# A change to a kernel

A Trainium2 kernel in Tile for eight cores. Each change is traced through the code before it is run; then its result is given, and at the end why.

## The inputs

From the reference program:

~~~python
D_MODEL = 2048
BATCH = 1
SEQ = 512
DEPTH = 1
DIFF_HEADS = 8
DIFF_D = 64
NSA_HEADS = 8
NSA_KV = 2
NSA_GROUP = NSA_HEADS // NSA_KV
NSA_DK = 128
NSA_DV = 128
CMP_LEN = 32
CMP_STRIDE = 16
CMP_HIDDEN = 256
SLC_LEN = 64
SLC_TOPK = 16
WINDOW = 512
N_BUCKETS = 32
MAX_DISTANCE = 128
D_FF = 5632
CONV_W = 3
Q_BLOCK = 128
EPS = 1e-6
NEG = -1e30
FORCE = 1e30
TINY = 1e-30
DIFF_QK = DIFF_HEADS * 2 * DIFF_D
DIFF_V = DIFF_HEADS * 2 * DIFF_D
NSA_Q = NSA_HEADS * NSA_DK
NSA_K = NSA_KV * NSA_DK
NSA_V = NSA_KV * NSA_DV
N_GATES = NSA_HEADS * 3
SPLIT_SIZES = (DIFF_QK, DIFF_QK, DIFF_V, NSA_Q, NSA_K, NSA_V, NSA_K, NSA_V, NSA_K, NSA_V, N_GATES)
IN_COLS = 2 * DIFF_QK + DIFF_V + NSA_Q + 3 * (NSA_K + NSA_V) + N_GATES
MIX_WIDTH = DIFF_HEADS * 2 * DIFF_D + NSA_HEADS * NSA_DV
kernel_name = 'hybrid_diffattn_nsa_convglu_block'
_drawn_inputs = setup_float32
def setup_float32(seed: int = 0) -> dict:
    key = jax.random.key(0)
    ks = jax.random.split(key, 24)
    f32 = jnp.float32
    def nrm(k, shape, scale):
        return jax.random.normal(k, shape, f32) * scale
    def gain(k, shape):
        return 1.0 + 0.05 * jax.random.normal(k, shape, f32)
    return {
        'x': nrm(ks[0], (BATCH, SEQ, D_MODEL), 1.0),
        'pre_mix_norm': gain(ks[1], (DEPTH, D_MODEL)),
        'w_in': nrm(ks[2], (DEPTH, D_MODEL, IN_COLS), D_MODEL ** -0.5),
        'lambda_q1': nrm(ks[3], (DEPTH, DIFF_D), 0.1),
        'lambda_k1': nrm(ks[4], (DEPTH, DIFF_D), 0.1),
        'lambda_q2': nrm(ks[5], (DEPTH, DIFF_D), 0.1),
        'lambda_k2': nrm(ks[6], (DEPTH, DIFF_D), 0.1),
        'diff_subln': gain(ks[7], (DEPTH, 2 * DIFF_D)),
        'cmp_pos_k': nrm(ks[8], (DEPTH, CMP_LEN, NSA_DK), 0.1),
        'cmp_pos_v': nrm(ks[9], (DEPTH, CMP_LEN, NSA_DV), 0.1),
        'cmp_k_w1': nrm(ks[10], (DEPTH, CMP_LEN * NSA_DK, CMP_HIDDEN), (CMP_LEN * NSA_DK) ** -0.5),
        'cmp_k_w2': nrm(ks[11], (DEPTH, CMP_HIDDEN, NSA_DK), CMP_HIDDEN ** -0.5),
        'cmp_v_w1': nrm(ks[12], (DEPTH, CMP_LEN * NSA_DV, CMP_HIDDEN), (CMP_LEN * NSA_DV) ** -0.5),
        'cmp_v_w2': nrm(ks[13], (DEPTH, CMP_HIDDEN, NSA_DV), CMP_HIDDEN ** -0.5),
        'rel_bias': nrm(ks[14], (N_BUCKETS, DIFF_HEADS + NSA_HEADS), 0.5),
        'w_out': nrm(ks[15], (DEPTH, MIX_WIDTH, D_MODEL), MIX_WIDTH ** -0.5),
        'post_mix_norm': gain(ks[16], (DEPTH, D_MODEL)),
        'pre_ffn_norm': gain(ks[17], (DEPTH, D_MODEL)),
        'w_up': nrm(ks[18], (DEPTH, D_MODEL, 2 * D_FF), D_MODEL ** -0.5),
        'conv_w': nrm(ks[19], (DEPTH, CONV_W, 2 * D_FF), CONV_W ** -0.5),
        'conv_b': nrm(ks[20], (DEPTH, 2 * D_FF), 0.01),
        'w_down': nrm(ks[21], (DEPTH, D_FF, D_MODEL), D_FF ** -0.5),
        'post_ffn_norm': gain(ks[22], (DEPTH, D_MODEL)),
    }
def setup_float32(seed=0):
    import zlib
    import numpy as np
    out = dict(_drawn_inputs(seed))
    spreads = {}
    factors = {'lambda_q2': 8.0, 'cmp_pos_k': 8.0, 'conv_b': 6.92}
    for name, (base, spread) in spreads.items():
        noise = np.random.default_rng([zlib.crc32(name.encode()), seed]).standard_normal(out[name].shape)
        drawn = base * np.exp(spread * noise) if base else spread * noise
        out[name] = __import__('jax').numpy.asarray(drawn.astype(out[name].dtype))
    for name, factor in factors.items():
        out[name] = (out[name] * factor).astype(out[name].dtype)
    return out
def setup_inputs():
    return {k: jnp.asarray(v).astype(jnp.bfloat16) for k, v in setup_float32(0).items()}
~~~

## The kernel

This version passes the check below. Parts that the changes do not touch are left out, as marked.

~~~python
import math
import numpy as np
import ml_dtypes
import concourse.bass as bass
from concourse import mybir
BF = mybir.dt.bfloat16
F32 = mybir.dt.float32
AF = mybir.ActivationFunctionType
OP = mybir.AluOpType
AX = mybir.AxisListType
GROUPS = [list(range(8))]
ALL = ("core_a", "core_b", "hbm")
D = 2048
EPS = 1e-6
TINY = 1e-30
RD = 1.0 / math.sqrt(2048.0)
GC = math.sqrt(2.0 / math.pi)
NEG = -1e30
LAM_INIT = 0.8 - 0.6 * math.exp(-0.0)
class _Sched:
    HOP = 0.12
    def __init__(self, cap):
        self.cap, self.ops = cap, []
    def op(self, eng, dur, fn, r=(), w=(), h=(), rank=0, lat=0.0):
        engs = eng if isinstance(eng, tuple) else (eng,)
        durs = dur if isinstance(dur, tuple) else (dur,) * len(engs)
        self.ops.append(dict(engs=engs, durs=durs, fn=fn, r=r, w=w, h=h, rank=rank, lat=lat, seq=len(self.ops)))
# ... lines 28 to 91 left out
def input_shard_spec():
    return {
        "w_down": (None, None, ALL),
        "w_out": (None, None, ALL),
        "post_mix_norm": (None, ALL),
        "pre_ffn_norm": (None, ALL),
        "post_ffn_norm": (None, ALL),
        "cmp_k_w1": (None, "hbm", None),
        "cmp_v_w1": (None, "hbm", None),
    }
# ... lines 102 to 115 left out
def kernel(tc, ins, outs):
# ... lines 117 to 126 left out
    cmask_d = nc.inline_tensor(np.ascontiguousarray(cm), name="cmask_c")
    def ag(dst, src, pattern, stream):
        with tc.collective(replica_groups=GROUPS, shared_outs=[dst], sems=1, stream=stream) as cc:
            (recv,) = cc.sems
            inc = cc.remote_dma_broadcast_einops(dst, src, remote_sem=recv, repeat=pattern)
            cc.wait_inc(recv, inc, acquire=[dst])
            return cc.last_trigger
    from contextlib import ExitStack
    es = ExitStack()
    with es:
        per = es.enter_context(tc.sbuf_pool(name="per", bufs=1))
        psa = es.enter_context(tc.psum_pool(name="psa", bufs=4))
        psb = es.enter_context(tc.psum_pool(name="psb", bufs=4))
        dram = es.enter_context(tc.tile_pool(name="dram", bufs=1, space=bass.MemoryType.DRAM))
        def bank_a(shape, dt=F32):
            return psa.tile(shape, dt, name="a", tag="a")
        def bank_b(shape, dt=F32):
            return psb.tile(shape, dt, name="b", tag="b")
# ... lines 145 to 149 left out
        ident = per.tile([128, 128], BF, name="ident")
        identf = per.tile([128, 128], F32, name="identf")
        flip = per.tile([128, 128], BF, name="flip")
        onehot = per.tile([33, 640], BF, name="onehot")
        cmask = per.tile([128, 4, 31], F32, name="cmask")
        onesf = per.tile([128, 128], F32, name="onesf")
        mhalf = per.tile([128, 4], F32, name="mhalf")
        wout = per.tile([128, 16, 256], BF, name="wout")
        wu = per.tile([128, 16, 1408], BF, name="wu")
        xres = per.tile([128, 4, 256], BF, name="xres")
        g1b = per.tile([128, 256], BF, name="g1b")
        g2b = per.tile([128, 256], BF, name="g2b")
        g3b = per.tile([128, 256], BF, name="g3b")
        dqT = per.tile([128, 512], BF, name="dqT")
        dkT = per.tile([128, 512], BF, name="dkT")
        nqT = per.tile([128, 512], BF, name="nqT")
        dv = per.tile([128, 4, 128], BF, name="dv")
        gates = per.tile([128, 4, 3], F32, name="gates")
        kvx = [per.tile([128, 8, 256], BF, name="kvx%d" % u) for u in range(2)]
        cxx = per.tile([128, 8, 64], BF, name="cxx")
        w2 = per.tile([128, 2, 2, 128], BF, name="w2")
        bt = [per.tile([128, 512], F32, name="bt%d" % h) for h in range(2)]
        vs = per.tile([128, 4, 128], BF, name="vs")
        vw = per.tile([128, 4, 128], BF, name="vw")
        kcT = per.tile([128, 31], BF, name="kcT")
        vc = per.tile([31, 128], BF, name="vc")
        pcT = per.tile([32, 4, 128], BF, name="pcT")
        ssx = per.tile([128, 4], F32, name="ssx")
        rs = per.tile([128, 4], F32, name="rs")
        rsh = per.tile([128, 4], F32, name="rsh")
        rsb = per.tile([128, 512], F32, name="rsb")
        gcol = per.tile([128, 18], F32, name="gcol")
        convc = per.tile([128, 4, 12], F32, name="convc")
        neglam = per.tile([128, 1], F32, name="neglam")
        coef = per.tile([128, 4, 4], F32, name="coef")
        posT = per.tile([128, 2, 2, 16], F32, name="posT")
        hid = per.tile([128, 2, 2, 31], BF, name="hid")
        pa_ = ExitStack()
        pb_ = ExitStack()
        p1 = pa_.enter_context(tc.sbuf_pool(name="p1", bufs=1))
        p2a = es.enter_context(tc.sbuf_pool(name="p2a", bufs=1, side="right"))
        B = {"x2": p2a.tile([128, 4, 256], F32, name="x2"),
             "mixA": [p2a.tile([128, 8, 2, 128], BF, name="mixA%d" % t) for t in range(4)],
             "stA": [p2a.tile([128, 8, 3], F32, name="stA%d" % t) for t in range(4)]}
        p1b = pb_.enter_context(tc.sbuf_pool(name="p1b", bufs=1, side="right"))
        E = mybir.EngineType
        with tc.manual_schedule(engines={E.PE, E.DVE, E.Activation, E.SP}):
            xr = [p1.tile([128, D], BF, name="xr%d" % t) for t in range(4)]
            wA = p1.tile([128, 16, 256], BF, name="wA")
            wA2 = wu[:, 13:16, :].rearrange("p a b -> p (a b)")[:, 0:4096].rearrange("p (k c) -> p k c", c=256)
            scr2 = p1.tile([128, D], BF, name="scr2")
            scr = p1.tile([128, D], BF, name="scr")
            grow = p1.tile([17, 128], BF, name="grow")
            prow = p1.tile([64, 128], BF, name="prow")
            tabs = p1.tile([33, 2], BF, name="tabs")
            rrow = p1.tile([2, 640], BF, name="rrow")
            hank = [p1b.tile([128, 512], BF, name="hank%d" % h) for h in range(2)]
            lamp = p1b.tile([128, 2, 64], F32, name="lamp")
            dgf = p1.tile([128, 4, 128], F32, name="dgf")
            xT = p1b.tile([128, 16, 512], BF, name="xT")
            wB = p1b.tile([128, 16, 260], BF, name="wB")
            w1 = p1b.tile([128, 16, 256], BF, name="w1")
            exch = p1b.tile([128, 512], BF, name="exch")
            cxo = p1b.tile([128, 64], BF, name="cxo")
            cmpT = p1b.tile([128, 512], BF, name="cmpT")
            blk = p1b.tile([128, 31, 16], BF, name="blk")
            pos_sel = p1b.tile([128, 16], F32, name="pos_sel")
            crow = p1b.tile([11, 4, 128], BF, name="crow")
            lamv = p1b.tile([128, 4, 64], BF, name="lamv")
            lams = p1b.tile([128, 2], F32, name="lams")
            rdram = dram.tile([2, 640], BF, name="rdram")
# ... lines 221 to 226 left out
            def load_w(dst, c0, n, k0, k1, src0):
                nc.sync.dma_start(
                    out=dst[:, k0:k1, c0:c0 + n],
                    in_=w_in[0, k0 * 128:k1 * 128, bass.ds(src0, n)].rearrange("(k p) c -> p k c", p=128))
# ... lines 231 to 274 left out
            def pass1(k0, k1):
                for k in range(k0, k1):
                    for c in range(2):
                        mm_ = nc.tensor.matmul(acc[c][:], wA[:, k, c * 128:(c + 1) * 128], xT[:, k, :], start=k == 0, stop=k == 15)
                    marks.append(mm_)
# ... lines 280 to 301 left out
            for i in list(nc.cur_bb.bb.instructions[n0:]):
                if "DMA" in type(i).__name__.upper():
                    tc.add_manual_dep(i, marks[4].ins.name, mybir.DependencyInfo(mybir.DependencyClass.Sync, mybir.DependencyReason.DATA), reason="paced loads")
                    break
            rd_ = nc.sync.dma_start(out=rdram[:], in_=rrow[:])
        def w1_load(nm):
            for l in range(0, 16, 2):
                nc.sync.dma_start(out=w1[:, l:l + 2, :], in_=ins[nm][0, l * 128:l * 128 + 256, :].rearrange("(l p) h -> p l h", p=128))
# ... lines 310 to 341 left out
        at = es.enter_context(tc.sbuf_pool(name="at", bufs=2, reuse_waits="tile"))
        hpre = at.tile([128, 2, 62], F32, name="hpre", bufs=1)
        hsq = at.tile([128, 2, 62], F32, name="hsq", bufs=1)
        lc = at.tile([128, 4, 31], F32, name="lc", bufs=1)
        cneg = at.tile([128, 4, 31], F32, name="cneg", bufs=1)
        pc = at.tile([128, 4, 32], BF, name="pc", bufs=1)
        cst = at.tile([128, 3, 4], F32, name="cst", bufs=1)
        def kv(i, c0, n):
            u = c0 // 256
            return kvx[u][:].rearrange("p (g i) f -> p g i f", g=2)[:, bass.ds(tgrp, 1), i, c0 - 256 * u:c0 - 256 * u + n].rearrange("p g f -> p (g f)")
        vgrp = vpid // 4
        E = mybir.EngineType
        V, S, T, G = nc.vector, nc.scalar, nc.tensor, nc.gpsimd
        cap = {"a": 4, "b": 4, "pt": 4, "mix": 4, "ods": 2, "dgo": 2, "cv": 4, "yg": 2, "h2": 2, "h2l": 2, "fo": 2, "act": 2, "actA": 2, "fin": 2}
        for m in range(4):
            cap["p%d" % m] = 2
            cap["dg%d" % m] = 2
        sch = _Sched(cap)
        op = sch.op
        C = 0.075 / 128
        st_ = {}
        def pe(n):
            return 0.03 + C * n
        def actt(n, acc=False):
            return 0.06 + 0.00083 * n + (0.095 if acc else 0.0)
        def dvp(n):
            return 0.07 + 0.00105 * n
        def ev_cmp():
            V.tensor_tensor(out=cmpT[:], in0=acc[0][:], in1=rsb[:], op=OP.mult)
        def ev_blk():
            c3 = cmpT[:].rearrange("p (c l) -> p c l", l=16)
            V.tensor_tensor(out=blk[:], in0=c3[:, bass.ds(vpid % 2, 31), :],
                            in1=pos_sel[:].unsqueeze(1).broadcast_to([128, 31, 16]), op=OP.add)
        def ev_kv():
            V.tensor_tensor(out=exch[:], in0=acc[1][:], in1=rsb[:], op=OP.mult)
        def ev_dq(u):
            c = slice(u * 256, u * 256 + 256)
            V.scalar_tensor_tensor(out=dqT[:, c], in0=acc[2][:, c], scalar=0.125, in1=rsb[:, c], op0=OP.mult, op1=OP.mult)
        def ev_dk(u):
            c = slice(u * 256, u * 256 + 256)
            V.tensor_tensor(out=dkT[:, c], in0=acc[3][:, c], in1=rsb[:, c], op=OP.mult)
        def ev_nq(u):
            c = slice(u * 256, u * 256 + 256)
            V.scalar_tensor_tensor(out=nqT[:, c], in0=st_["nqp"][:, c], scalar=128.0 ** -0.5, in1=rsb[:, c], op0=OP.mult, op1=OP.mult)
        op("D", 0.6, ev_cmp, r=("p1",), w=("cmpT",), h=(("a", "acc0"),), rank=-9)
        op("D", 0.6, ev_blk, r=("cmpT",), w=("blk",), rank=-9)
        op("D", 0.6, ev_kv, r=("p1",), w=("exch",), h=(("a", "acc1"),), rank=-8)
        op("G", 0.1, lambda: ag(kvx[0][:], exch[:, 0:256], "R p f -> S p R f", "kv"), r=("exch",), w=(("kvx", 0),), rank=-8, lat=5.5)
        def kv_second():
            trig = ag(kvx[1][:], exch[:, 256:512], "R p f -> S p R f", "kv2")
            tc.add_manual_dep(trig.ins, st_["nq_last"].ins.name, mybir.DependencyInfo(mybir.DependencyClass.Sync, mybir.DependencyReason.DATA), reason="after the loads")
            return trig
        op("G", 0.1, kv_second, r=("exch", ("nq", 0, 12)), w=(("kvx", 1),), rank=-3, lat=5.5)
        def nq(u, k0, k1):
            if u == 0 and k0 == 0:
                st_["nqp"] = bank_a([128, 512])
            c = slice(u * 256, u * 256 + 256)
            for k in range(k0, k1):
                mm = T.matmul(st_["nqp"][:, c], wB[:, k, 0:128], xT[:, k, c], start=k == 0, stop=k == 15)
            if u == 0:
                st_["nq_last"] = mm
        def qk(u, k0, k1):
            if u == 0 and k0 == 0:
                acc.extend([bank_a([128, 512]), bank_a([128, 512])])
            cc = slice(u * 256, u * 256 + 256)
            for k in range(k0, k1):
                for c in range(2):
                    T.matmul(acc[2 + c][:, cc], wA2[:, k, c * 128:(c + 1) * 128], xT[:, k, cc], start=k == 0, stop=k == 15)
# ... lines 410 to 425 left out
        def compress(i):
            if i == 0:
                st_["hp"] = bank_b([128, 2, 32])
            h = i // 2
            for l in range((i % 2) * 8, (i % 2) * 8 + 8):
                T.matmul(st_["hp"][:, h, 0:31], w1[:, l, h * 128:(h + 1) * 128],
                         blk[:, :, l], start=l == 0, stop=l == 15)
# ... lines 433 to 436 left out
        def cx_copy():
            st_["cxo"] = V.tensor_copy(cxo[:, 0:62].rearrange("p (h c) -> p h c", h=2), st_["hp"][:, :, 0:31])
        def wu_load():
            wup = ins["w_up"][0].rearrange("(k p) (a c) -> p k a c", p=128, a=2)
            wuv = wu[:].rearrange("p k (a c) -> p k a c", a=2)
            for a in range(2):
                for k in range(0, 16, 2):
                    nc.sync.dma_start(out=wuv[:, k:k + 2, a, 0:256], in_=wup[:, k:k + 2, a, bass.ds(pid * 704, 256)])
            for a in range(2):
                for k in range(16):
                    nc.sync.dma_start(out=wuv[:, k, a, 256:704], in_=wup[:, k, a, bass.ds(pid * 704 + 256, 448)])
        def late_loads():
            n0 = len(nc.cur_bb.bb.instructions)
            for k0 in range(0, 16, 2):
                nc.sync.dma_start(out=wout[:, k0:k0 + 2, :], in_=ins["w_out"][0, k0 * 128:(k0 + 2) * 128, :].rearrange("(k p) c -> p k c", p=128))
            nc.sync.dma_start(out=xres[:], in_=x[0, :, bass.ds(pid * 256, 256)].rearrange("(t p) c -> p t c", p=128))
            nc.sync.dma_start(out=g1b[:], in_=ins["post_mix_norm"][0:1, :].broadcast_to([128, 256]))
            nc.sync.dma_start(out=g2b[:], in_=ins["pre_ffn_norm"][0:1, :].broadcast_to([128, 256]))
            nc.sync.dma_start(out=g3b[:], in_=ins["post_ffn_norm"][0:1, :].broadcast_to([128, 256]))
            for i in list(nc.cur_bb.bb.instructions[n0:]):
                if "DMA" in type(i).__name__.upper():
                    tc.add_manual_dep(i, st_["cxo"].ins.name, mybir.DependencyInfo(mybir.DependencyClass.Sync, mybir.DependencyReason.DATA), reason="after the exchange starts")
                    break
        op("SP", 0.01, wu_load, r=("late", ("qk", 1, 12)), w=("late2",), rank=-6)
        op("SP", 0.01, late_loads, r=("cxo",), w=("late",), rank=-6)
        op("G", 0.1, lambda: ag(cxx[:], cxo[:], "R p f -> S p R f", "cx"), r=("cxo",), w=("cxx",), rank=-6, lat=5.5)
        def bias(h):
            st_["bt", h] = bank_b([128, 512])
            T.matmul(st_["bt", h][:], flip[:], hank[h][:], start=True, stop=True)
# ... lines 466 to 468 left out
        def lam():
            V.tensor_tensor(out=lamp[:], in0=lamv[:, 0:4:2, :], in1=lamv[:, 1:4:2, :], op=OP.mult)
            V.tensor_reduce(out=lams[:], in_=lamp[:], axis=AX.X, op=OP.add)
        def lam2():
            V.tensor_scalar(out=lams[:, 0:1], in0=lams[:, 0:1], scalar1=LAM_INIT, scalar2=None, op0=OP.add)
            V.tensor_tensor(out=neglam[:], in0=lams[:, 1:2], in1=lams[:, 0:1], op=OP.subtract)
            V.memset(coef[:, :, 0:1], 1.0)
            V.tensor_copy(coef[:, :, 1:2], neglam[:].unsqueeze(1).broadcast_to([128, 4, 1]))
# ... lines 477 to 479 left out
        def conv_consts():
            st_["cvp"] = bank_b([128, 4, 12], BF)
            for j in range(4):
                T.transpose(st_["cvp"][:, j, 0:11], crow[:, j, :], ident[0:11, 0:11])
        op("P", 0.15, conv_consts, r=("p1",), w=("cvp",), h=(("b", "cvp"),), rank=140)
        op("D", 0.12, lambda: V.tensor_copy(convc[:, :, 0:11], st_["cvp"][:, :, 0:11]), r=("cvp",), w=("convc",), h=(("b", "cvp"),), rank=140)
        op("G", 0.6, lambda: G.tensor_scalar(out=cneg[:], in0=cmask[:], scalar1=1.0, scalar2=-NEG, op0=OP.subtract, op1=OP.mult), r=("cmask",), w=("cneg",), rank=-5)
        def dv_mm(t):
            st_["dv", t] = bank_b([128, 132])
            for k in range(16):
                T.matmul(st_["dv", t][:, 0:131], xT[:, k, t * 128:(t + 1) * 128], wB[:, k, 128:259], start=k == 0, stop=k == 15)
        def gate_fin(t):
            V.tensor_scalar(out=gates[:, t, :], in0=gates[:, t, :], scalar1=0.5, scalar2=0.5, op0=OP.mult, op1=OP.add)
            V.tensor_copy(coef[:, t, 2:4], gates[:, t, 1:3])
# ... lines 494 to 498 left out
            op("D", 0.2, lambda t=t: gate_fin(t), r=(("gt", t),), w=(("gate", t),), rank=rk)
        def open_p2():
            pb_.close()
            B["p2"] = p2 = es.enter_context(tc.sbuf_pool(name="p2", bufs=1, side="right", reuse_waits="tile"))
            B["wd"] = wd = p2.tile([128, 8, 5, 256], BF, name="wd")
            B["wdr"] = wdr = p2.tile([128, 4, 256], BF, name="wdr")
            B["h2T"] = p2.tile([128, 16, 514], BF, name="h2T")
            wdn = ins["w_down"][0]
            for R in range(8):
                for i0, i1 in ((0, 2), (2, 4), (4, 5)):
                    nc.sync.dma_start(out=wd[:, R, i0:i1, :], in_=wdn[R * 704 + i0 * 128:R * 704 + i1 * 128, :].rearrange("(i p) c -> p i c", p=128))
            for par, rows in ((0, slice(64, 128)), (1, slice(0, 64))):
                nc.sync.dma_start(out=wdr[rows, :, :], in_=wdn.rearrange("(r e q) c -> q r e c", q=704, e=2)[640:704, :, par])
            G.memset(B["h2T"][:, :, 0:2], 0.0)
        op("SP", 0.01, open_p2, r=tuple(("dvp", t) for t in range(4)) + ("cxx", ("kvx", 0), ("kvx", 1), ("nqT", 0), ("nqT", 1), ("qk", 1, 12), ("bt", 0), ("bt", 1), ("coef", 0), "convc"), w=("P2",), rank=-20)
        def kv_tr(j, u):
            st_["kv", j, u] = bank_b([128, 2, 128], BF)
            for t in range(2):
                T.transpose(st_["kv", j, u][:, t, :], kv(2 * j + 1, u * 256 + t * 128, 128), ident[:])
# ... lines 518 to 524 left out
        def g1():
            c4 = cxx[:].rearrange("p (g a b) f -> p g a b f", g=2, a=2)
            V.tensor_tensor(out=hpre[:], in0=c4[:, bass.ds(vgrp, 1), :, 0, 0:62].rearrange("p g a f -> p (g a) f"),
                            in1=c4[:, bass.ds(vgrp, 1), :, 1, 0:62].rearrange("p g a f -> p (g a) f"), op=OP.add)
            V.tensor_tensor(out=hsq[:], in0=hpre[:], in1=hpre[:], op=OP.mult)
        def g2():
            V.tensor_scalar(out=hsq[:], in0=hsq[:], scalar1=GC * 0.044715, scalar2=GC, op0=OP.mult, op1=OP.add)
            V.tensor_tensor(out=hsq[:], in0=hsq[:], in1=hpre[:], op=OP.mult)
        def g3():
            V.tensor_scalar(out=hsq[:], in0=hsq[:], scalar1=0.5, scalar2=0.5, op0=OP.mult, op1=OP.add)
            V.tensor_tensor(out=hid[:].rearrange("p a h c -> p a (h c)"), in0=hsq[:], in1=hpre[:], op=OP.mult)
# ... lines 536 to 539 left out
        def kc_mm():
            st_["kc"] = bank_b([128, 32])
            for h in range(2):
                T.matmul(st_["kc"][:, 0:31], w2[:, 0, h, :], hid[:, 0, h, :], start=h == 0, stop=h == 1)
        def vc_mm():
            st_["vc"] = bank_b([31, 128])
            for h in range(2):
                T.matmul(st_["vc"][:], hid[:, 1, h, :], w2[:, 1, h, :], start=h == 0, stop=h == 1)
        def lc_mm(u):
            st_["lp", u] = bank_b([128, 4, 32])
            for t in range(2 * u, 2 * u + 2):
                T.matmul(st_["lp", u][:, t, 0:31], nqT[:, t * 128:(t + 1) * 128], kcT[:], start=True, stop=True)
        cnm = at.tile([128, 4], F32, name="cnm", bufs=1)
        def c1(t):
            V.tensor_tensor_reduce(out=lc[:, t, :], in0=st_["lp", t // 2][:, t, 0:31], in1=cneg[:, t, :], scale=-1.0, scalar=3.0e38,
                                   op0=OP.add, op1=OP.min, accum_out=cnm[:, t:t + 1])
        def c3_(t):
            V.tensor_tensor_reduce(out=lc[:, t, :], in0=lc[:, t, :], in1=cmask[:, t, :], scale=1.0, scalar=0.0,
                                   op0=OP.mult, op1=OP.add, accum_out=cst[:, 1, t:t + 1])
        def c4_(t):
            V.tensor_scalar(out=cst[:, 1, t:t + 1], in0=cst[:, 1, t:t + 1], scalar1=TINY, scalar2=None, op0=OP.max)
        def c4b(t):
            V.reciprocal(out=cst[:, 1, t:t + 1], in_=cst[:, 1, t:t + 1])
        def c5(t):
            V.tensor_scalar(out=pc[:, t, 0:31], in0=lc[:, t, :], scalar1=cst[:, 1, t:t + 1], scalar2=gates[:, t, 0:1], op0=OP.mult, op1=OP.mult)
        def pc_tr(t0, t1):
            st_["pc", t0] = bank_b([32, 4, 128], BF)
            for t in range(t0, t1):
                T.transpose(st_["pc", t0][0:31, t, :], pc[:, t, 0:31], ident[:])
# ... lines 569 to 571 left out
        op(("S", "D"), (0.17, 0.2), {"S": lambda: S.copy(vc[:], st_["vc"][:]), "D": lambda: V.tensor_copy(vc[:], st_["vc"][:])},
           r=("vcp",), w=("vc",), h=(("b", "vc"),), rank=0)
# ... lines 574 to 590 left out
        def attention(t):
            nk = (t + 1) * 128
            qs = slice(t * 128, (t + 1) * 128)
            A = {}
            for h in range(2):
                rk = t * 100 + 30 * h
                def scores(h, i):
                    if i == 0:
                        A["lsum", h] = at.tile([128, 2], F32, name="lsum%d" % h, bufs=3)
                        A["nmx", h] = at.tile([128, 2], F32, name="nmx%d" % h, bufs=3)
                        A["cc", h] = at.tile([128, 2], F32, name="cc%d" % h, bufs=3)
                    A["s", h, i] = sp = bank_a([128, 512])
                    if h == 0:
                        rows = slice(i * 64, i * 64 + 64)
                        T.matmul(sp[:, 0:nk], dqT[rows, qs], dkT[rows, 0:nk], start=True, stop=True)
                    else:
                        for c0 in range(0, nk, 256):
                            T.matmul(sp[:, c0:min(nk, c0 + 256)], nqT[:, qs], kv(2 * i, c0, min(nk - c0, 256)), start=True, stop=True)
                def smax(h, i):
                    sp = A["s", h, i]
                    V.tensor_tensor_reduce(out=sp[:, 0:nk], in0=sp[:, 0:nk], in1=bt[h][:, 384 - t * 128:512],
                                           scale=-1.0, scalar=3.0e38, op0=OP.add, op1=OP.min, accum_out=A["nmx", h][:, i:i + 1])
                def sexp(h, i):
                    m = 2 * h + i
                    A["p", m] = p = at.tile([128, 512], BF, name="p%d" % m, bufs=2)
                    S.activation(p[:, 0:nk], A["s", h, i][:, 0:nk], AF.Exp, bias=A["nmx", h][:, i:i + 1], scale=-1.0,
                                 accum_out=A["lsum", h][:, i:i + 1])
                def sdiag(h, i, e):
                    m = 2 * h + i
                    A["dg", m] = d = at.tile([128, 128], BF, name="dg%d" % m, bufs=2)
                    if e == "S":
                        S.activation(d[:], ident[:], AF.Copy, scale=A["cc", h][:, i:i + 1])
                    else:
                        V.tensor_scalar(out=d[:], in0=ident[:], scalar1=A["cc", h][:, i:i + 1], scalar2=None, op0=OP.mult)
# ... lines 625 to 642 left out
            def tr(key, ms):
                A["pp", key] = pp = bank_b([128, 4, 128])
                A["pt", key] = at.tile([128, 4, 128], BF, name="pt", bufs=4)
                for kb in range(t + 1):
                    for i, m in enumerate(ms):
                        T.matmul(pp[:, kb, :], A["p", m][:, kb * 128:(kb + 1) * 128], A["dg", m][:], start=i == 0, stop=i == len(ms) - 1)
            def tr_ev(key, e):
                o, i_ = A["pt", key][:, 0:t + 1, :], A["pp", key][:, 0:t + 1, :]
                S.copy(o, i_) if e == "S" else V.tensor_copy(o, i_)
            for key, ms, rk in (("d", (0, 1), t * 100 + 10), ("s", (2,), t * 100 + 40), ("w", (3,), t * 100 + 41)):
                hh = (("b", "pp", t, key), ("pt", t, key))
                op("P", pe(nk * len(ms)), lambda key=key, ms=ms: tr(key, ms), r=tuple(("x", t, m) for m in ms) + tuple(("dg", t, m) for m in ms),
                   w=(("pp", t, key),), h=hh + tuple(("p%d" % m, t) for m in ms) + tuple(("dg%d" % m, t) for m in ms), rank=rk)
                op(("S", "D"), (actt(nk), dvp(nk)), {e: (lambda key=key, e=e: tr_ev(key, e)) for e in "SD"}, r=(("pp", t, key),), w=(("pt", t, key),), h=hh, rank=rk)
            def pv_d():
                A["od"] = bank_b([128, 128])
                for kb in range(t + 1):
                    T.matmul(A["od"][:], A["pt", "d"][:, kb, :], dv[:, kb, :], start=kb == 0, stop=kb == t)
            def od_sq():
                A["sso"] = at.tile([128, 2], F32, name="sso", bufs=3)
                osq = at.tile([128, 128], BF, name="osq", bufs=1)
                S.activation(osq[:], A["od"][:], AF.Square, accum_out=A["sso"][:, 0:1])
            def od_cp():
                A["ods"] = at.tile([128, 128], BF, name="ods")
                V.tensor_copy(A["ods"][:], A["od"][:])
            def od_g(e):
                A["dgo"] = at.tile([128, 128], BF, name="dgo")
                if e == "S":
                    S.activation(A["dgo"][:], ident[:], AF.Copy, scale=A["sso"][:, 1:2])
                else:
                    V.tensor_scalar(out=A["dgo"][:], in0=ident[:], scalar1=A["sso"][:, 1:2], scalar2=None, op0=OP.mult)
            def od_t():
                A["odt"] = bank_b([128, 128])
                T.matmul(A["odt"][:], A["ods"][:], A["dgo"][:], start=True, stop=True)
            def get_mix():
                if "mix" not in A:
                    A["mix"] = at.tile([128, 2, 128], BF, name="mix", bufs=4)
                return A["mix"]
            rk = t * 100 + 50
            ho = ("b", "od", t)
            op("P", pe(nk), pv_d, r=(("pt", t, "d"),) + tuple(("dv", j) for j in range(t + 1)), w=(("od", t),), h=(ho, ("pt", t, "d")), rank=rk)
            op("S", actt(128, True), od_sq, r=(("od", t),), w=(("sq", t),), h=(ho,), rank=rk)
            op("D", 0.2, od_cp, r=(("od", t),), w=(("ods", t),), h=(ho, ("ods", t)), rank=rk + 1)
            op("D", 0.08, lambda: V.tensor_scalar(out=A["sso"][:, 1:2], in0=A["sso"][:, 0:1], scalar1=1.0 / 128, scalar2=EPS, op0=OP.mult, op1=OP.add),
               r=(("sq", t),), w=(("r1", t),), rank=rk)
            op("G", 0.55, lambda: G.tensor_tensor(out=A["sso"][:, 1:2], in0=A["sso"][:, 1:2], in1=mhalf[:, 0:1], op=OP.pow), r=(("r1", t),), w=(("r2", t),), rank=rk)
            op(("D", "S"), (0.17, 0.3), {e: (lambda e=e: od_g(e)) for e in "SD"}, r=(("r2", t),), w=(("dgo", t),), h=(("dgo", t),), rank=rk)
            op("P", 0.1, od_t, r=(("dgo", t), ("ods", t)), w=(("odt", t),), h=(("b", "odt", t), ("ods", t), ("dgo", t)), rank=rk)
            op("S", 0.25, lambda: S.activation(get_mix()[:, 0, :], A["odt"][:], AF.Copy, scale=gcol[:, 17:18]), r=(("odt", t),), w=(("m0", t),), h=(("b", "odt", t), ("mix", t)), rank=rk)
            def pv_n():
                A["on"] = on = bank_b([128, 128])
                T.matmul(on[:], vc[:], pcT[0:31, t, :], start=True, stop=False)
                for kb in range(t + 1):
                    T.matmul(on[:], vs[:, kb, :], A["pt", "s"][:, kb, :], start=False, stop=False)
                for kb in range(t + 1):
                    T.matmul(on[:], vw[:, kb, :], A["pt", "w"][:, kb, :], start=False, stop=kb == t)
            hn = ("b", "on", t)
            op("P", pe(2 * nk + 128), pv_n, r=(("pt", t, "s"), ("pt", t, "w"), *((("v", j, u) for j in range(2) for u in range(t // 2 + 1))), "vc", ("pcT", t)), w=(("on", t),),
               h=(hn, ("pt", t, "s"), ("pt", t, "w")), rank=rk)
            op(("S", "D"), (actt(128), 0.2), {"S": lambda: S.copy(get_mix()[:, 1, :], A["on"][:]), "D": lambda: V.tensor_copy(get_mix()[:, 1, :], A["on"][:])},
               r=(("on", t),), w=(("m1", t),), h=(hn, ("mix", t)), rank=rk)
            op("G", 0.15, lambda: ag(B["mixA"][t][:], A["mix"][:], "R p j f -> S p R j f", "mix%d" % t), r=(("m0", t), ("m1", t)), w=(("mixA", t),),
               h=(("mix", t),), rank=rk, lat=4.2)
            def out_mm(j):
                if j == 0:
                    A["y"] = bank_b([128, 256])
                for n in range(4 * j, 4 * j + 4):
                    T.matmul(A["y"][:], B["mixA"][t][:, n % 8, n // 8, :], wout[:, n, :], start=n == 0, stop=n == 15)
            def y_sq():
                A["st"] = at.tile([128, 3], F32, name="st", bufs=4)
                sc = at.tile([128, 256], BF, name="sc")
                S.activation(sc[:], A["y"][:], AF.Square, scale=RD, accum_out=A["st"][:, 0:1])
            def y_g():
                A["yg"] = at.tile([128, 256], F32, name="yg")
                V.tensor_tensor(out=A["yg"][:], in0=A["y"][:], in1=g1b[:], op=OP.mult)
            def y_x():
                sc2 = at.tile([128, 256], BF, name="sc2", tag="sc")
                V.tensor_tensor_reduce(out=sc2[:], in0=A["y"][:], in1=xg[:, t, :], scale=2.0 / D, scalar=0.0,
                                       op0=OP.mult, op1=OP.add, accum_out=A["st"][:, 1:2])
            def y_gsq():
                sc = at.tile([128, 256], BF, name="sc")
                S.activation(sc[:], A["yg"][:], AF.Square, scale=RD, accum_out=A["st"][:, 2:3])
            rk = t * 100 + 20
            hy = ("b", "y", t)
            for j in range(4):
                op("P", 0.55 if t == 0 else 0.7, lambda j=j: out_mm(j), r=(("mixA", t),) + ((("y", t, j - 1),) if j else ()), w=(("y", t, j),), h=(hy,), rank=rk)
            op("D", 0.36, y_g, r=(("y", t, 3),), w=(("yg", t),), h=(hy, ("yg", t)), rank=rk)
            op("S", 0.37, y_sq, r=(("y", t, 3),), w=(("q0", t),), h=(hy,), rank=rk)
            op("S", 0.4, y_gsq, r=(("yg", t), ("q0", t)), w=(("q2", t),), h=(("yg", t),), rank=rk)
            op("D", 0.36, y_x, r=(("y", t, 3), ("q0", t), ("xg", t)), w=(("q1", t),), h=(hy,), rank=rk)
            op("G", 0.15, lambda: ag(B["stA"][t][:], A["st"][:], "R p f -> S p R f", "st%d" % t), r=(("q0", t), ("q1", t), ("q2", t)), w=(("stA", t),), rank=rk, lat=3.8)
            def n1():
                A["tot"] = at.tile([128, 4], F32, name="tot", bufs=3)
                A["r12"] = at.tile([128, 2], F32, name="r12", bufs=3)
                sr = at.tile([128, 8], F32, name="sr")
                V.tensor_tensor_reduce(out=sr[:], in0=B["stA"][t][:, :, 0], in1=onesf[:, 0:8], scale=1.0, scalar=EPS, op0=OP.mult, op1=OP.add, accum_out=A["tot"][:, 0:1])
            def na():
                return G.tensor_tensor(out=A["r12"][:, 0:1], in0=A["tot"][:, 0:1], in1=mhalf[:, 0:1], op=OP.pow)
            def nb():
                A["bs"] = at.tile([128, 2], F32, name="bs", bufs=3)
                V.tensor_reduce(out=A["tot"][:, 1:3], in_=B["stA"][t][:, :, 1:3].rearrange("p r f -> p f r"), axis=AX.X, op=OP.add)
                V.reciprocal(out=A["bs"][:, 0:1], in_=A["tot"][:, 0:1])
                V.scalar_tensor_tensor(out=A["bs"][:, 1:2], in0=A["tot"][:, 2:3], scalar=A["bs"][:, 0:1], in1=ssx[:, t:t + 1], op0=OP.mult, op1=OP.add)
            def n5():
                return G.tensor_scalar(out=A["r12"][:, 1:2], in0=A["r12"][:, 0:1], scalar1=A["tot"][:, 1:2], scalar2=A["bs"][:, 1:2], op0=OP.mult, op1=OP.add)
            def nc_():
                return G.tensor_tensor(out=A["r12"][:, 1:2], in0=A["r12"][:, 1:2], in1=mhalf[:, 0:1], op=OP.pow)
            def n8():
                V.scalar_tensor_tensor(out=B["x2"][:, t, :], in0=A["yg"][:], scalar=A["r12"][:, 0:1], in1=xres[:, t, :], op0=OP.mult, op1=OP.add)
            def n9():
                A["h2"] = at.tile([128, 256], BF, name="h2")
                V.scalar_tensor_tensor(out=A["h2"][:], in0=B["x2"][:, t, :], scalar=A["r12"][:, 1:2], in1=g2b[:], op0=OP.mult, op1=OP.mult)
            def n10():
                A["h2p"] = bank_b([128, 2, 128], BF)
                for j in range(2):
                    T.transpose(A["h2p"][:, j, :], A["h2"][:, j * 128:(j + 1) * 128], ident[:])
            def n11():
                A["h2l"] = at.tile([128, 2, 128], BF, name="h2l")
                V.tensor_copy(A["h2l"][:], A["h2p"][:])
# ... lines 762 to 773 left out
        xg = at.tile([128, 4, 256], BF, name="xg", bufs=1)
# ... lines 775 to 778 left out
        acts = [at.tile([128, 6, 128], BF, name="act%d" % i, bufs=1) for i in range(2)]
        for i in range(2):
            G.memset(acts[i][0:64, 5, :], 0.0)
        def ffn(t):
            A = {}
# ... lines 784 to 789 left out
            where[4], where[9], where[10] = ("rst", 0), ("rst", 1), ("rst", 2)
            tags = {"gat": "p0", "upt": "p1", "rst": "p2"}
            def mm(idx):
                A["u", idx] = u = bank_a([128, 130])
                h2T = B["h2T"]
                for k in range(16):
                    if idx < 10:
                        c0 = idx * 128 if idx < 5 else 704 + (idx - 5) * 128
                        T.matmul(u[:], wu[:, k, c0:c0 + 128], h2T[:, k, rhs], start=k == 0, stop=k == 15)
                    else:
                        T.matmul(u[0:64, :], wu[:, k, 640:704], h2T[:, k, rhs], start=k == 0, stop=k == 15)
                        T.matmul(u[64:128, :], wu[:, k, 1344:1408], h2T[:, k, rhs], start=k == 0, stop=k == 15)
            def e1(idx):
                A["cv", idx] = cv = at.tile([128, 128], F32, name="cv", bufs=4)
                S.activation(cv[:], A["u", idx][:, 2:130], AF.Identity, bias=convc[:, 3, idx:idx + 1], scale=convc[:, 2, idx:idx + 1])
            def e2(idx):
                cv = A["cv", idx]
                V.scalar_tensor_tensor(out=cv[:], in0=A["u", idx][:, 1:129], scalar=convc[:, 1, idx:idx + 1], in1=cv[:], op0=OP.mult, op1=OP.add)
            def e3(idx):
                b, j = where[idx]
                if b not in A:
                    A[b] = at.tile([128, 512], BF, name=b, tag=tags[b])
                V.scalar_tensor_tensor(out=A[b][:, j * 128:(j + 1) * 128], in0=A["u", idx][:, 0:128], scalar=convc[:, 0, idx:idx + 1], in1=A["cv", idx][:], op0=OP.mult, op1=OP.add)
            rk = 1000 + t * 100
            prev = ()
            for n, idx in enumerate((0, 5, 1, 6, 2, 7, 3, 8, 4, 9, 10)):
                hu, hc, hb = ("a", "u", t, idx), ("cv", t, idx), (tags[where[idx][0]], "u", t)
                op("P", 1.08, lambda idx=idx: mm(idx), r=dep + ("convc",) + prev, w=(("u", t, idx),), h=(hu,), rank=rk)
                prev = (("u", t, idx),)
# ... lines 819 to 821 left out
            def get_act():
                if "act" not in A:
                    A["act"] = acts[t % 2]
                return A["act"]
            def ge(o, i_):
                S.activation(o(), i_(), AF.Gelu_apprx_tanh)
            def mu(o, a, b):
                V.tensor_tensor(out=o(), in0=a(), in1=b(), op=OP.mult)
            ex = tuple(exps)
            ha = ("act", t)
            hg, hq, hr = ("p0", "u", t), ("p1", "u", t), ("p2", "u", t)
            op("S", 0.6, lambda: ge(lambda: A["gat"][:], lambda: A["gat"][:]), r=tuple(("c", t, i) for i in range(4)) + ex, w=(("ga", t),), h=(hg,), rank=rk + 2)
            op("D", 0.4, lambda: mu(lambda: get_act()[:, 0:4, :].rearrange("p i f -> p (i f)"), lambda: A["gat"][:], lambda: A["upt"][:]),
               r=(("ga", t),) + tuple(("c", t, i) for i in range(5, 9)), w=(("a0", t),), h=(hg, hq, ha), rank=rk + 2)
            op("S", 0.2, lambda: ge(lambda: A["rst"][:, 0:128], lambda: A["rst"][:, 0:128]), r=(("c", t, 4),) + ex, w=(("gb", t),), h=(hr,), rank=rk + 2)
            op("D", 0.2, lambda: mu(lambda: get_act()[:, 4, :], lambda: A["rst"][:, 0:128], lambda: A["rst"][:, 128:256]), r=(("gb", t), ("c", t, 9)), w=(("a1", t),), h=(hr, ha), rank=rk + 2)
            op("S", 0.2, lambda: ge(lambda: A["rst"][64:128, 384:512], lambda: A["rst"][0:64, 256:384]), r=(("c", t, 10),) + ex, w=(("gc", t),), h=(hr,), rank=rk + 2)
            op("D", 0.2, lambda: mu(lambda: get_act()[64:128, 5, :], lambda: A["rst"][64:128, 384:512], lambda: A["rst"][64:128, 256:384]), r=(("gc", t),), w=(("a2", t),), h=(hr, ha), rank=rk + 2)
            def send_act():
                A["actA"] = B["p2"].tile([128, 8, 6, 128], BF, name="actA", tag="actA", bufs=2)
                return ag(A["actA"][:], A["act"][:], "R p i f -> S p R i f", "act%d" % (t % 2))
            op("G", 0.15, send_act, r=(("a0", t), ("a1", t), ("a2", t)), w=(("actA", t),), h=(ha, ("actA", t)), rank=rk, lat=7.0)
            def pair(e):
                v = A["actA"][:].rearrange("p (r e) i f -> p r e i f", e=2)
                o, i_ = v[0:64, :, 0, 5, :], v[64:128, :, 1, 5, :]
                S.copy(o, i_) if e == "S" else V.tensor_copy(o, i_)
            op(("D", "S"), (0.35, 0.48), {e: (lambda e=e: pair(e)) for e in "SD"}, r=(("actA", t),), w=(("pair", t),), h=(("actA", t),), rank=rk - 300)
            def down(j):
                if j == 0:
                    A["y"] = bank_b([128, 256])
                y, actA = A["y"], A["actA"]
                for R in (2 * j, 2 * j + 1):
                    for i in range(5):
                        T.matmul(y[:], actA[:, R, i, :], B["wd"][:, R, i, :], start=j == 0 and R == 0 and i == 0, stop=False)
                if j == 3:
                    for R in range(4):
                        T.matmul(y[:], actA[:, 2 * R, 5, :], B["wdr"][:, R, :], start=False, stop=R == 3)
            rk = 1000 + (t + 2) * 100 + 50
            hy = ("b", "z", t)
            prev = ()
            for j in range(4):
                op("P", 1.32 if j < 3 else 1.84, lambda j=j: down(j), r=(("actA", t),) + prev + ((("pair", t),) if j == 3 else ()), w=(("z", t, j),), h=(hy, ("actA", t)), rank=rk)
                prev = (("z", t, j),)
            def d1():
                A["st"] = at.tile([128, 1], F32, name="st3", bufs=4)
                sc = at.tile([128, 256], BF, name="sc")
                S.activation(sc[:], A["y"][:], AF.Square, scale=RD, accum_out=A["st"][:, 0:1])
            def d2():
                A["yg"] = at.tile([128, 256], F32, name="yg3", tag="yg")
                V.tensor_tensor(out=A["yg"][:], in0=A["y"][:], in1=g3b[:], op=OP.mult)
            def d3():
                A["stB"] = B["p2"].tile([128, 8, 1], F32, name="stB", tag="stB", bufs=4)
                return ag(A["stB"][:], A["st"][:], "R p f -> S p R f", "st%d" % t)
            def d4():
                A["tot"] = at.tile([128, 2], F32, name="tot3")
                sr = at.tile([128, 8], F32, name="sr")
                V.tensor_tensor_reduce(out=sr[:], in0=A["stB"][:, :, 0], in1=onesf[:, 0:8], scale=1.0, scalar=EPS, op0=OP.mult, op1=OP.add, accum_out=A["tot"][:, 0:1])
            def d6():
                return G.tensor_tensor(out=A["tot"][:, 1:2], in0=A["tot"][:, 0:1], in1=mhalf[:, 0:1], op=OP.pow)
            def d7():
                A["fo"] = at.tile([128, 256], BF, name="fo")
                V.scalar_tensor_tensor(out=A["fo"][:], in0=A["yg"][:], scalar=A["tot"][:, 1:2], in1=B["x2"][:, t, :], op0=OP.mult, op1=OP.add)
            def d8():
                A["fin"] = B["p2"].tile([128, 8, 256], BF, name="fin", tag="fin", bufs=2)
                return ag(A["fin"][:], A["fo"][:], "R p f -> S p R f", "fin%d" % (t % 2))
            def d9():
                nc.sync.dma_start(out=out[0, t * 128:(t + 1) * 128, :], in_=A["fin"][:].rearrange("p r f -> p (r f)"))
            rk -= 160
            op("S", 0.37, d1, r=(("z", t, 3),), w=(("d1", t),), h=(hy,), rank=rk)
            op("D", 0.36, d2, r=(("z", t, 3),), w=(("d2", t),), h=(hy, ("yg", "z", t)), rank=rk)
            op("G", 0.15, d3, r=(("d1", t),), w=(("d3", t),), rank=rk, lat=3.8)
            op("D", 0.1, d4, r=(("d3", t),), w=(("d4", t),), rank=rk)
            op("G", 0.55, d6, r=(("d4", t),), w=(("d6", t),), rank=rk)
            op("D", 0.4, d7, r=(("d6", t), ("d2", t), ("x2", t)), w=(("d7", t),), h=(("yg", "z", t), ("fo", t)), rank=rk)
            op("G", 0.15, d8, r=(("d7", t),), w=(("d8", t),), h=(("fo", t), ("fin", t)), rank=rk, lat=4.2)
            op("SP", 0.1, d9, r=(("d8", t),), w=(("d9", t),), h=(("fin", t),), rank=rk, lat=3.0)
        for t in range(4):
            ffn(t)
# ... lines 900 to 912 left out
~~~

## The check

Each version is built for the chip and then run in the instruction-level simulator with its race detector on. The run must end, and the outputs must be finite and agree with the reference within bounds. A version can fail by a data race, a semaphore race, a deadlock, NaN or inf, wrong values, a read of memory that it has not written, or a refusal by the build. The simulator fills memory that was never written with NaN and refuses most reads of bytes that still belong to an earlier tile. Tile gives a tile its slot at its first write; tiles of one tag take their slots in the order in which the code first writes them, while other ready work may be reordered; a deadlock over slots is found when the kernel is built. The race detector takes semaphore waits and drains, with what follows from them, as order. Queue order serves between TensorE's matmuls and transposes, except in the row-tile case below; on another engine it does not order a compute instruction's write after an earlier compute instruction's read, whatever the distance. It also counts as data races, when nothing orders them, two engines on one PSUM bank and 32-partition quadrant, reads included; two matmuls from different row tiles of one tiling mode into one bank and quadrant; and two Pool instructions in which different Q7 cores both read or both write the same 16 partitions, the cores being counted from each operand's start partition. A wait on an engine's compute instruction covers its earlier compute instructions. Most reads of SBUF or PSUM bytes last written under another tensor's name are refused, padding included.

## Change 1, to the kernel above

~~~diff
--- before.py
+++ after.py
@@ -352,7 +352,7 @@
         vgrp = vpid // 4
         E = mybir.EngineType
         V, S, T, G = nc.vector, nc.scalar, nc.tensor, nc.gpsimd
-        cap = {"a": 4, "b": 4, "pt": 4, "mix": 4, "ods": 2, "dgo": 2, "cv": 4, "yg": 2, "h2": 2, "h2l": 2, "fo": 2, "act": 2, "actA": 2, "fin": 2}
+        cap = {"a": 4, "b": 4, "pt": 4, "mix": 4, "ods": 2, "dgo": 2, "cv": 4, "yg": 2, "h2": 2, "h2l": 2, "fo": 2, "act": 2, "actA": 3, "fin": 2}
         for m in range(4):
             cap["p%d" % m] = 2
             cap["dg%d" % m] = 2
@@ -838,7 +838,7 @@
             op("S", 0.2, lambda: ge(lambda: A["rst"][64:128, 384:512], lambda: A["rst"][0:64, 256:384]), r=(("c", t, 10),) + ex, w=(("gc", t),), h=(hr,), rank=rk + 2)
             op("D", 0.2, lambda: mu(lambda: get_act()[64:128, 5, :], lambda: A["rst"][64:128, 384:512], lambda: A["rst"][64:128, 256:384]), r=(("gc", t),), w=(("a2", t),), h=(hr, ha), rank=rk + 2)
             def send_act():
-                A["actA"] = B["p2"].tile([128, 8, 6, 128], BF, name="actA", tag="actA", bufs=2)
+                A["actA"] = B["p2"].tile([128, 8, 6, 128], BF, name="actA", tag="actA", bufs=3)
                 return ag(A["actA"][:], A["act"][:], "R p i f -> S p R i f", "act%d" % (t % 2))
             op("G", 0.15, send_act, r=(("a0", t), ("a1", t), ("a2", t)), w=(("actA", t),), h=(ha, ("actA", t)), rank=rk, lat=7.0)
             def pair(e):
~~~

### Trace

1. Hunk 1 changes `cap["actA"]` from 2 to 3, the count that the list scheduler allows for the holder key `("actA", t)`. Hunk 2 changes the `actA` tile in `B["p2"]` from `bufs=2` to `bufs=3`, with shape [128, 8, 6, 128] BF unchanged. The places touched are the `actA` tag, pool `p2` on the right side of SBUF, and the collective streams `"act%d" % (t % 2)`. No PSUM bank, index or operand changes.

2. Do the cap and the slots agree? Trips t=0, 1, 2 take slots 0, 1, 2, and t=3 reuses slot 0 after `pair(0)` and `down` of t=0, which hold `("actA", t)`. Both numbers are 3, so the model never allows more live tiles than the pool holds. The body of `order` is left out, but no slot cycle shows in the printed lines.

3. Could the earlier send at t=2 collide on stream "act0" or on `acts[0]`? `get_act` returns `acts[t % 2]`, and `("act", t)` still has cap 2. The send at t=2 reads `acts[0]`, which the `mu` ops rewrote after the t=0 broadcast had read it; these are tile dependencies. Its receive is `cc.wait_inc(recv, inc, acquire=[dst])` with dst slot 2. No other tile owns slot 2, and dst is acquired before remote writes are accepted. The t=2 send is a collective of its own on the stream, as before.

4. Is the third slot read before it is written? `ag` fills all eight R blocks of [128, 6, 128], including rows 0:64 of block 5. The source has those from `G.memset(acts[i][0:64, 5, :], 0.0)`. `pair` then overwrites the even ranks' half. Every byte that `down` reads is written under this tile's name.

5. Does it fit? One `actA` buffer is 8*6*128*2 = 12,288 bytes per partition, so growth is 12,288 bytes. This is large and must be added up.

6. Pool `per`, bytes per partition. Large tiles: `wu` 45,056, `wout` 8,192, `kvx` 8,192, `bt` 4,096, `xres` 2,048, `rsb` 2,048, g1b to g3b 1,536. `dqT`, `dkT`, `nqT`, `dv`, `vs`, `vw`, `cxx`, `w2` and `pcT` are 1,024 each, 9,216 together. `onehot` is 1,280, and the remaining small ones come to 3,298. The sum is 84,962.

7. Pool `p2a`: `x2` 4,096, `mixA` 4*4,096 = 16,384, `stA` 384, giving 20,864. Pool `p2` before: `wd` 20,480, `wdr` 2,048, `h2T` 16,448, `actA` 24,576, `stB` 4*32 = 128, `fin` 8,192, giving 71,872. After, it is 84,160.

8. Pool `at`: compression tiles 2,304, `lsum`/`nmx`/`cc` 576, p0 to p3 8,192, dg 2,048, `pt` 4,096, `sso`+`osq`+`ods`+`dgo` 1,376, `mix` 2,048, `st`+`sc`+`yg` 3,200, `tot`/`r12`/`sr`/`bs` 352, `h2`+`h2l` 2,048, `xg` 2,048, `acts` 3,072, `cv` 2,048, `st3`+`tot3` 192, `fo` 1,024. The sum is 34,624, without any tile in the lines left out.

9. All four pools coexist in the FFN: `per`, `p2a`, `at` and `p2` are entered on `es`, which stays open. Only `p1b` is closed by `pb_.close()`. Before: 84,962 + 20,864 + 71,872 + 34,624 = 212,322. After: 224,610. Padding of small tiles to 32 bytes adds about 250.

10. What is the limit? The Trainium skill (SBUF) gives 224 KiB active per partition on trn2, about 208 KiB usable after the 16 KiB descriptor scratch: 212,992 bytes. Before, about 212,570 fits with some 400 bytes to spare. After, about 224,860 exceeds it by roughly 11,870 bytes.

11. Could a freed region absorb the growth? The space of `p1` and `p1b` is already what `at` and `p2` use, and step 9 does not count it. `reuse_waits="tile"` orders reuse of freed bytes but adds none. If the scratch were not reserved, 229,376 would leave about 4.5 KiB; the printed lines show no setting of that scratch.

12. Weighed: the slots, streams and bytes of the third buffer close in steps 2 to 4. The fault is space: on every schedule the four live pools need about 219.6 KiB where about 208 KiB is usable. The forecast is that the build refuses the kernel when `p2` and `at` are placed, before anything runs.

Verdict before the run: the build refuses it (chance of passing: 12 in 100).

### Result

The version was refused by the build.

~~~text
ValueError: Not enough space for pool "p2" with 82.1875 kb per partition, max_allocated=0 in MemoryType.SB. There was 70.4375 kb per partition left
Pool allocated at kernel.py:502
~~~

## Trying a fix

Steps 7 and 12 found it: 82.1875 kb is the 84,160 bytes of `p2`; 70.4375 kb, 72,128 bytes, were left. A repair must free 12,032 bytes. `kvx` and `mixA[0]`, dead late, can hold 12,288 bytes of `wd`. The stream count must also follow `bufs=3`.

~~~diff
--- before.py
+++ after.py
@@ -501,10 +501,10 @@
             pb_.close()
             B["p2"] = p2 = es.enter_context(tc.sbuf_pool(name="p2", bufs=1, side="right", reuse_waits="tile"))
-            B["wd"] = wd = p2.tile([128, 8, 5, 256], BF, name="wd")
+            B["wd"] = wd = p2.tile([128, 8, 2, 256], BF, name="wd")
             B["wdr"] = wdr = p2.tile([128, 4, 256], BF, name="wdr")
             B["h2T"] = p2.tile([128, 16, 514], BF, name="h2T")
             wdn = ins["w_down"][0]
             for R in range(8):
-                for i0, i1 in ((0, 2), (2, 4), (4, 5)):
+                for i0, i1 in ((0, 2),):
                     nc.sync.dma_start(out=wd[:, R, i0:i1, :], in_=wdn[R * 704 + i0 * 128:R * 704 + i1 * 128, :].rearrange("(i p) c -> p i c", p=128))
             for par, rows in ((0, slice(64, 128)), (1, slice(0, 64))):
@@ -840,5 +840,5 @@
             def send_act():
                 A["actA"] = B["p2"].tile([128, 8, 6, 128], BF, name="actA", tag="actA", bufs=3)
-                return ag(A["actA"][:], A["act"][:], "R p i f -> S p R i f", "act%d" % (t % 2))
+                return ag(A["actA"][:], A["act"][:], "R p i f -> S p R i f", "act%d" % (t % 3))
             op("G", 0.15, send_act, r=(("a0", t), ("a1", t), ("a2", t)), w=(("actA", t),), h=(ha, ("actA", t)), rank=rk, lat=7.0)
             def pair(e):
@@ -853,5 +853,6 @@
                 for R in (2 * j, 2 * j + 1):
                     for i in range(5):
-                        T.matmul(y[:], actA[:, R, i, :], B["wd"][:, R, i, :], start=j == 0 and R == 0 and i == 0, stop=False)
+                        w_ = B["wd"][:, R, i, :] if i < 2 else B["wds"][i - 2][:, R, :]
+                        T.matmul(y[:], actA[:, R, i, :], w_, start=j == 0 and R == 0 and i == 0, stop=False)
                 if j == 3:
                     for R in range(4):
@@ -861,5 +862,5 @@
             prev = ()
             for j in range(4):
-                op("P", 1.32 if j < 3 else 1.84, lambda j=j: down(j), r=(("actA", t),) + prev + ((("pair", t),) if j == 3 else ()), w=(("z", t, j),), h=(hy, ("actA", t)), rank=rk)
+                op("P", 1.32 if j < 3 else 1.84, lambda j=j: down(j), r=(("actA", t), "wds") + prev + ((("pair", t),) if j == 3 else ()), w=(("z", t, j),), h=(hy, ("actA", t)), rank=rk)
                 prev = (("z", t, j),)
             def d1():
@@ -896,4 +897,12 @@
             op("G", 0.15, d8, r=(("d7", t),), w=(("d8", t),), h=(("fo", t), ("fin", t)), rank=rk, lat=4.2)
             op("SP", 0.1, d9, r=(("d8", t),), w=(("d9", t),), h=(("fin", t),), rank=rk, lat=3.0)
+        def wd_rest():
+            wdn = ins["w_down"][0]
+            B["wds"] = [B["mixA"][0][:].rearrange("p r j f -> p r (j f)"), kvx[0][:], kvx[1][:]]
+            for i, d in enumerate(B["wds"]):
+                for R in range(8):
+                    r0 = R * 704 + (i + 2) * 128
+                    nc.sync.dma_start(out=d[:, R, :], in_=wdn[r0:r0 + 128, :])
+        op("SP", 0.01, wd_rest, r=tuple(("on", j) for j in range(4)) + (("y", 0, 3),), w=("wds",), rank=360, lat=6.0)
         for t in range(4):
             ffn(t)
~~~

`p2` returns to 71,872 bytes, 256 below the space left, with three `actA` buffers kept. The late loads follow every printed reader of `kvx` and `mixA[0]` in code order, and `down` waits for them. Stream and slot of `actA` now repeat together at t=3. Risks are a left-out reader of `kvx`, a limit on streams, and a changed list order that exposes a slot cycle or a race. On balance a pass is likelier than not. Chance of passing: 74 in 100.

The patched version passed the check.

The run confirms, in the simulator and not on a chip, that the patch cures the space fault with all three `actA` buffers kept. "The stream count must also follow `bufs=3`" is not shown: no run tested `t % 3` alone. It gives up early loading of three fifths of the `wd` blocks, and every `down` now waits for `"wds"`, hence for `("on", 3)`. That no left-out line reads `kvx` or `mixA[0]` late was assumed.

## Why change 1 failed

The rule comes from the message: a pool must fit whole in the bytes per partition still free when it is allocated, beside every pool open at that moment. Before the change the lines were protected only by margin: with `bufs=2` the same tiles left 256 bytes free, and one more `actA` buffer needs 12,288.

On a chip. The build refuses this version, so no program exists and nothing reaches a chip.

The trace in hindsight. The forecast was right. Steps 5 to 10 decided it: growth of 12,288 bytes against a nearly full partition, and `p2` sums that recount exactly.

Step 3 is false at "dst is acquired before remote writes are accepted": `acquire=[dst]` makes this core's later accesses wait for the count.

Step 10's "some 400 bytes to spare" was 256, and "roughly 11,870 bytes" was 12,032. Step 8 warned that left-out tiles were uncounted.

Step 11's claim about `p1` space rested on a close that is not printed. The result settles its scratch doubt: 224 KiB was not available to these pools. Step 2's reading of slots rested partly on the left-out `order`; the patched version, with cap and `bufs` still at 3, met no slot cycle. No second fault showed.

To carry over. When a change raises `bufs` on a large tile, multiply out the added bytes per partition and add up every pool live at that moment; if the space is full, look for a dead buffer and the dependency that makes its reuse safe.
